# A change to a kernel

A Trainium2 kernel in Tile for eight cores. Each change is traced through the code before it is run; then its result is given, and at the end why.

## The inputs

From the reference program:

~~~python
D_MODEL = 1024
BATCH = 1
SEQ = 512
DEPTH = 1
N_META = 16
N_HEADS = 8
N_KV_HEADS = 2
HEAD_DIM = 128
Q_PER_KV = N_HEADS // N_KV_HEADS
ATTN_WIDTH = N_HEADS * HEAD_DIM
KV_WIDTH = N_KV_HEADS * HEAD_DIM
WINDOW = 128
BLOCK = 128
LRU_WIDTH = D_MODEL
LRU_BLOCKS = 8
LRU_BLOCK_DIM = LRU_WIDTH // LRU_BLOCKS
CONV_WIDTH = 4
LRU_C = 8.0
N_GROUPS = 4
EXPERTS_PER_GROUP = 4
N_EXPERTS = N_GROUPS * EXPERTS_PER_GROUP
TOP_K = 2
EXPERT_FF = 512
N_BRANCHES = 2
IN_WIDTH = ATTN_WIDTH + 2 * KV_WIDTH + 2 * LRU_WIDTH + N_BRANCHES * D_MODEL
IN_SPLITS = (ATTN_WIDTH, ATTN_WIDTH + KV_WIDTH, ATTN_WIDTH + 2 * KV_WIDTH,
             ATTN_WIDTH + 2 * KV_WIDTH + LRU_WIDTH, ATTN_WIDTH + 2 * KV_WIDTH + 2 * LRU_WIDTH)
EPS = 1e-6
NEG_INF = -1e30
kernel_name = 'hybrid_rglru_swa_hmoe_encoder_block'
~~~

The reference program's inputs, by name, type and shape, before any split over the cores:

~~~text
x: bfloat16 [1, 512, 1024]
meta_tokens: bfloat16 [16, 1024]
norm_mix_g: bfloat16 [1, 1024]
w_in: bfloat16 [1, 1024, 5632]
conv_w: bfloat16 [1, 4, 1024]
conv_b: bfloat16 [1, 1024]
lru_w_a: bfloat16 [1, 2, 8, 128, 128]
lru_b_a: bfloat16 [1, 2, 1024]
lru_w_x: bfloat16 [1, 2, 8, 128, 128]
lru_b_x: bfloat16 [1, 2, 1024]
lru_lambda: bfloat16 [1, 2, 1024]
attn_sink: bfloat16 [1, 8]
w_attn_branch: bfloat16 [1, 1024, 1024]
w_rec_branch: bfloat16 [1, 1024, 1024]
w_out: bfloat16 [1, 1024, 1024]
norm_ffn_g: bfloat16 [1, 1024]
w_group: bfloat16 [1, 1024, 4]
b_group: bfloat16 [1, 4]
w_router: bfloat16 [1, 1024, 16]
b_router: bfloat16 [1, 16]
moe_w_gate: bfloat16 [1, 16, 1024, 512]
moe_w_up: bfloat16 [1, 16, 1024, 512]
moe_w_down: bfloat16 [1, 16, 512, 1024]
final_norm_g: bfloat16 [1024]
~~~

## The kernel

This version passes the check below. Parts that the changes do not touch are left out, as marked.

~~~python
import numpy as np
from concourse import mybir
import concourse.bass as bass
from concourse.libnrt import PhysicalAddress
from concourse.replica_groups import get_dma_mask_from_physical, logical_to_physical_core_id
FP = mybir.dt.float32
BF = mybir.dt.bfloat16
AF = mybir.ActivationFunctionType
OP = mybir.AluOpType
AX = mybir.AxisListType
CORES = ("core_a", "core_b", "hbm")
NCORE = 8
D = 1024
KT = 8
T = 528
META = 16
REAL = 512
OWN = 64
EPS = 1e-6
NF = 12
def input_shard_spec():
    return {
# ... lines 23 to 34 left out
def _const_table():
    p = np.arange(128)
    tri = (p[:, None] < p[None, :]).astype(np.float64)
    sel = (p[:, None] % 16 == np.arange(16)[None, :]).astype(np.float64)
    tab = np.concatenate([tri, sel], axis=1)
    import ml_dtypes
    return tab.astype(ml_dtypes.bfloat16)
def kernel(tc, ins, outs):
# ... lines 43 to 56 left out
    ):
        def S(shape, dt, name, tag=None, bufs=None):
            if tag is None:
                return sb.tile(shape, dt, name=name)
            return sb.tile(shape, dt, name=name, tag=tag, bufs=bufs)
        def F(shape, dt, name):
            return S(shape, dt, name, tag="f", bufs=NF)
        def P1(shape, dt=FP):
            return ps1.tile(shape, dt, name="bank")
        def P2():
            return ps2.tile([128, 2, 512], FP, name="bank2")
# ... lines 68 to 81 left out
        ) as cc:
            def send(dst, src, sem, **pattern):
                inc = cc.remote_dma_broadcast_einops(dst[:], src[:], remote_sem=sem, **pattern)
                cc.wait_inc(sem, inc, acquire=[dst[:]])
            TO_OWNER = "R (S b) a f -> S (R b) a f"
            def send_cols(dst, src, sem):
                send(dst.rearrange("p r c t -> p r (c t)"), src.rearrange("p r c t -> p r (c t)"), sem,
                     rearrange="R p S f -> S p R f")
# ... lines 90 to 95 left out
            def xhalf(h):
                nc.sync.dma_start(out=xall[:, :, h * 512:(h + 1) * 512],
                                  in_=x[0, :, h * 512:(h + 1) * 512].rearrange("(i p) f -> p i f", p=128))
# ... lines 99 to 103 left out
            def wcols(name, col):
                t = S([128, KT, 128], BF, name, name, 1)
                nc.sync.dma_start(
                    out=t[:], in_=w_in[0, :, bass.ds(col, 128)].rearrange("(k p) n -> p k n", p=128))
                return t
# ... lines 109 to 124 left out
            def wfull(name, src, after=None):
                t = S([128, KT, D], BF, name, "big", 3)
                if after is not None:
                    nc.vector.tensor_copy(t[0:1, 0, 0:1], after)
                nc.sync.dma_start(out=t[:], in_=src[0, :, :].rearrange("(k p) n -> p k n", p=128))
                return t
# ... lines 131 to 133 left out
            sinkb = S([128, 1], BF, "sinkb")
            wr = S([128, KT, 20], BF, "wr")
            bb = S([OWN, 20], BF, "bb")
            nc.sync.dma_start(out=ct[:], in_=const_dram[:, :])
            nc.sync.dma_start(out=wr[:, :, 0:4], in_=ins["w_group"][0, :, :].rearrange("(k p) n -> p k n", p=128))
            nc.sync.dma_start(out=wr[:, :, 4:20], in_=ins["w_router"][0, :, :].rearrange("(k p) n -> p k n", p=128))
            nc.sync.dma_start(out=bb[:, 0:4], in_=ins["b_group"][0:1, :].broadcast_to([OWN, 4]))
            nc.sync.dma_start(out=bb[:, 4:20], in_=ins["b_router"][0:1, :].broadcast_to([OWN, 16]))
            hres = S([OWN, D], BF, "hres")
            for a in range(4):
                nc.sync.dma_start(out=hres[16 * a:16 * a + 16, :], in_=x[0, bass.ds(pid * 16 + a * 128, 16), :])
            def wpart(t, src, ks, after=None):
                if after is not None:
                    nc.vector.tensor_copy(t[0:1, ks.start, 0:1], after)
                nc.sync.dma_start(out=t[:, ks, :], in_=src.rearrange("(k p) n -> p k n", p=128)[:, ks, :])
            Wr = S([128, KT, D], BF, "Wr", "big", 3)
            wpart(Wr, ins["w_rec_branch"][0, :, :], slice(0, 2))
            PE_, ACT_, DVE_, POOL_ = (mybir.EngineType.PE, mybir.EngineType.Activation, mybir.EngineType.DVE,
                                      mybir.EngineType.Pool)
            def warm(n, lhsT, rhs):
                pw = P1([128, 512])
                for _ in range(n):
                    nc.tensor.matmul(pw[:lhsT.shape[-1], :], lhsT, rhs, start=True, stop=True)
            def halves(ap):
                return ap.rearrange("p (j n) -> p j n", j=2)
            with tc.manual_schedule(engines={PE_, ACT_, DVE_, POOL_}):
# ... lines 160 to 230 left out
                def half(i, h):
                    return xall[:, i, h * 512:(h + 1) * 512]
                def sq_act(i, h):
                    nc.scalar.activation(junk[:, 0:512], half(i, h), AF.Square, accum_out=ss[:, h, i:i + 1])
                def sq_dve(i, h):
                    nc.vector.scalar_tensor_tensor(junk2[:, 0:512], half(i, h), 1.0, half(i, h), op0=OP.mult, op1=OP.mult,
                                                   accum_out=ss[:, h, i:i + 1])
                pts = {}
                def trans(k):
                    pts[k] = P1([128, 512], BF)
                    for i in range(4):
                        nc.tensor.transpose(pts[k][:, i * 128:(i + 1) * 128], xt[i][:, k * 128:(k + 1) * 128], ident)
                def split(k):
                    split_h(k)
                    split_l(k)
                def split_h(k):
                    nc.scalar.activation(nh[k][:, META:T], pts[k][:], AF.Identity, scale=gT[:, k:k + 1])
                def split_l(k):
                    nc.vector.scalar_tensor_tensor(nl[k][:, META:T], pts[k][:], gT[:, k:k + 1], nh[k][:, META:T],
                                                   op0=OP.mult, op1=OP.subtract)
                def mm_x(k):
                    for src in (nh, nl):
                        for j in range(2):
                            nc.tensor.matmul(zx[:, j, 0:264], w_xr[:, k, :], src[k][:, j * 264:(j + 1) * 264],
                                             start=(k == 0 and src is nh), stop=(k == KT - 1 and src is nl))
                def own_copy(kk):
                    for c in range(2):
                        nc.gpsimd.tensor_copy(nown[:, c, kk, 0:128], nhl[:, c, kk, bass.ds(j_p * 128 + META, 128)])
# ... lines 259 to 273 left out
                split(1)
                nc.scalar.copy(nhl[:, 0, :, 0:META], gm[:])
                nc.vector.tensor_tensor(nhl[:, 1, :, 0:META], gm[:], nhl[:, 0, :, 0:META], op=OP.subtract)
                split(2)
# ... lines 278 to 286 left out
                pms = P1([128, 128])
                nc.tensor.matmul(pms[:META, 0:1], sel8[:], msum[:], start=True, stop=True)
                nc.vector.tensor_copy(ss[:META, 0, 4:5], pms[:META, 0:1])
                nc.vector.tensor_scalar(rinv[:], ss[:, 0, :], 1.0 / D, EPS, op0=OP.mult, op1=OP.add)
# ... lines 291 to 303 left out
                split_h(7)
                nc.scalar.copy(rhl[:, :, 0], rinv[:, 0:5])
                mm_x(4)
                nc.vector.tensor_tensor(rhl[:, :, 1], rinv[:, 0:5], rhl[:, :, 0], op=OP.subtract)
                mm_x(5)
                prt = P1([128, 128], BF)
                nc.tensor.transpose(prt[:10, :], rhl[:].rearrange("p i c -> p (i c)"), ident)
                nc.scalar.copy(rinvT[:], prt[:10, :])
                split_l(7)
                rj = S([128, 1], FP, "rj")
# ... lines 314 to 316 left out
                for i in range(4):
                    nc.tensor.matmul(pr[:, 0, i * 128:(i + 1) * 128], hot[:, i, :], rinvT[:], start=True, stop=True)
                nc.tensor.matmul(pr[:, 1, 0:META], hot[:, 4, :], rinvT[:, 0:META], start=True, stop=True)
                nc.scalar.copy(Rr[:, META:T], pr[:, 0, :])
                nc.vector.tensor_copy(Rr[:, 0:META], pr[:, 1, 0:META])
                own_copy(slice(7, 8))
# ... lines 323 to 337 left out
                for i in range(4):
                    st = S([128, 401], FP, f"st{i}", "st", 4)
                    W_ = (min(3, i + 1) - max(0, i - 1) + 1) * 128 + META
# ... lines 341 to 351 left out
                def kc(f):
                    for k in range(KT):
                        for c in range(2):
                            f(k, c, (k, c) == (0, 0), (k, c) == (KT - 1, 1))
# ... lines 356 to 362 left out
                def mm_q(ks):
                    for k in ks:
                        for src in (nh, nl):
                            nc.tensor.matmul(zq[:], w_q[:, k, :], src[k][:, META:T],
                                             start=(k == 0 and src is nh), stop=(k == KT - 1 and src is nl))
                mm_q(range(0, 5))
                nc.vector.tensor_tensor(halves(xrp[:, 2:2 + T]), zx[:, :, 0:264], halves(Rr[:]), op=OP.mult)
# ... lines 370 to 383 left out
                nc.vector.tensor_tensor(k32[:, 0:128], pk[:, 0:128], Rr[:, bass.ds(j_v * 128 + META, 128)], op=OP.mult)
                nc.scalar.copy(xch[:], xc[:])
                nc.scalar.activation(skv[:, 2, :], pv[:, 0:128], AF.Identity, scale=rj[:])
                nc.vector.tensor_copy(skv[:, 0, :], k32[:, 0:128])
# ... lines 388 to 396 left out
                for g in range(4):
                    pg = P2()
                    for src in (xch, xcl):
                        for j in range(2):
                            nc.tensor.matmul(pg[:, j, 0:264], lw[:, g, :], src[:, j * 264:(j + 1) * 264],
                                             start=src is xch, stop=src is xcl)
                    t = F([128, T], FP, f"tau{g}")
                    bcol = (g // 2) if g % 2 == 0 else 2 + g // 2
# ... lines 405 to 431 left out
                def mm_y(ks):
                    for k in ks:
                        for src in (nh, nl):
                            nc.tensor.matmul(zy[:], w_yr[:, k, :], src[k][:, META:T],
                                             start=(k == 0 and src is nh), stop=(k == KT - 1 and src is nl))
                mm_y(range(0, 6))
                pvm = ps2.tile([META, 2, 128], BF, name="bank2")
# ... lines 439 to 471 left out
                def by_owner(ap):
                    return ap.rearrange("p (a s b) -> p s a b", s=8, b=16)
                def owners(t, c, a0=0, a1=4):
                    return t[:, :, c, 16 * a0:16 * a1].rearrange("p s (a b) -> p s a b", b=16)
# ... lines 476 to 478 left out
                def scores(i):
# ... lines 480 to 492 left out
                    W_ = nk + META
                    bs = 0 if i == 3 else 16 + boff
                    nc.vector.scalar_tensor_tensor(st[:, 0:W_], ps[:, 0:W_], scale, bias[:, bs:bs + W_],
                                                   op0=OP.mult, op1=OP.add)
                    mx = S([128, 4], FP, f"mx{i}")
                    nc.vector.tensor_reduce(mx[:, 0:1], st[:, 0:W_ + 1], axis=AX.X, op=OP.max)
                    nc.vector.tensor_scalar(mx[:, 1:2], mx[:, 0:1], -1.0, None, op0=OP.mult)
                    nc.scalar.activation(st[:, 0:W_ + 1], st[:, 0:W_ + 1], AF.Exp, bias=mx[:, 1:2], accum_out=mx[:, 2:3])
                    segs = [(ko + s * 128, 128) for s in range(nb_)] + [(mo, META)]
                    return st, mx, segs, b0, nb_
                def recip(i):
                    mx = pend[i][1]
                    nc.vector.reciprocal(mx[:, 3:4], mx[:, 2:3])
                def scale_p(i, st, mx, segs, b0, nb_):
                    W_ = nb_ * 128 + META
                    nc.scalar.activation(st[:, 0:W_], st[:, 0:W_], AF.Identity, scale=mx[:, 3:4])
                def probs(i, st, mx, segs, b0, nb_):
                    pT = P1([128, 4, 128])
                    Ph = S([128, 4, 128], BF, f"Ph{i}", "Ph", 2)
                    Pl = S([128, 4, 128], BF, f"Pl{i}", "Pl", 2)
                    for si, (so, sn) in enumerate(segs):
                        nc.tensor.transpose(pT[:sn, si, :], st[:, so:so + sn], idf[:])
                    nc.scalar.copy(Ph[:, 0:nb_, :], pT[:, 0:nb_, :])
                    nc.scalar.copy(Ph[:META, nb_, :], pT[:META, nb_, :])
                    nc.vector.tensor_tensor(Pl[:, 0:nb_, :], pT[:, 0:nb_, :], Ph[:, 0:nb_, :], op=OP.subtract)
                    nc.vector.tensor_tensor(Pl[:META, nb_, :], pT[:META, nb_, :], Ph[:META, nb_, :], op=OP.subtract)
                    return Ph, Pl
                def weigh(i, PP, st, mx, segs, b0, nb_):
                    if i % 2 == 0:
                        po_t[i // 2] = P1([128, 256])
                    po = po_t[i // 2][:, (i % 2) * 128:(i % 2) * 128 + 128]
                    nseg = len(segs)
                    full = [(n, si) for n in range(3) for si in range(nseg - 1)] + [(n, nseg - 1) for n in range(3)]
                    for n, si in full:
                        cp, cv = combos[n]
                        so, sn = segs[si]
                        vv = (vm[:, 0, :], vm[:, 1, :]) if si == nseg - 1 else (kv[:, b0 + si, 2, :], kv[:, b0 + si, 3, :])
                        nc.tensor.matmul(po, vv[cv], PP[cp][:sn, si, :], start=(n, si) == full[0], stop=(n, si) == full[-1])
                def attn_out(n):
                    src = by_owner(po_t[n][:])
                    h_, l_ = owners(sA, 0, 2 * n, 2 * n + 2), owners(sA, 1, 2 * n, 2 * n + 2)
                    nc.scalar.copy(h_, src)
                    nc.vector.tensor_tensor(l_, src, h_, op=OP.subtract)
                sG = S([128, 8, 2, 64], FP, "sG", "sg", 1)
                zg = []
                def gate(c, ks):
                    if not zg:
                        zg.append(P2())
                    for k in ks:
                        for src in (nh, nl):
                            nc.tensor.matmul(zg[0][:, c, :], w_g[:, k, c, :], src[k][:, META:T],
                                             start=(k == 0 and src is nh), stop=(k == KT - 1 and src is nl))
                zr = [F([128, REAL], FP, f"zr{c}") for c in range(2)]
                def gate_r(c):
                    nc.vector.tensor_tensor(zr[c][:], zg[0][:, c, :], Rr[:, META:T], op=OP.mult)
                def gate_act(c):
                    nc.scalar.activation(owners(sG, c), by_owner(zr[c][:]), AF.Tanh, scale=0.5)
                pend = [scores(0)]
                pxr = P1([128, 8, 64], BF)
                for k in range(KT):
                    nc.tensor.transpose(pxr[:, k, :], hres[:, k * 128:(k + 1) * 128], ident[:OWN, :OWN])
                xTo = S([128, 8, 64], BF, "xTo")
                nc.scalar.copy(xTo[:], pxr[:])
                mm_y(range(6, KT))
                y = F([128, REAL], FP, "y")
                nc.vector.tensor_tensor(y[:], zy[:], Rr[:, META:T], op=OP.mult)
                y2 = F([128, REAL], FP, "y2")
                nc.gpsimd.tensor_tensor(y2[:], y[:], y[:], op=OP.mult)
                nc.gpsimd.tensor_scalar(y2[:], y2[:], 0.044715, 1.0, op0=OP.mult, op1=OP.add)
                nc.gpsimd.tensor_tensor(y2[:], y2[:], y[:], op=OP.mult)
                pend.append(scores(1))
                hs = []
                def decay_in(dr, eng):
                    eng.tensor_tensor(tp_t[dr][:], tp_t[dr][:], ix_t[dr][:], op=OP.mult)
                def recur(dr):
                    a, u = a_t[dr], tp_t[dr]
                    h = F([128, T], FP, f"hd_scan{dr}")
                    if dr == 0:
                        nc.vector.tensor_tensor_scan(h[:], a[:], u[:], 0.0, op0=OP.mult, op1=OP.add)
                    else:
                        nc.vector.tensor_tensor_scan(h[:, ::-1], a[:, ::-1], u[:, ::-1], 0.0, op0=OP.mult, op1=OP.add)
                    hs.append(h)
                decay_in(0, nc.vector)
                recip(0)
                scale_p(0, *pend[0])
                pend.append(scores(2))
                recip(1)
                scale_p(1, *pend[1])
                recur(0)
                nc.scalar.activation(y2[:], y2[:], AF.Tanh, scale=0.7978845608028654)
                pend.append(scores(3))
                decay_in(1, nc.gpsimd)
                yg = F([128, REAL], FP, "yg")
                nc.gpsimd.tensor_tensor(yg[:], y2[:], y[:], op=OP.mult)
                nc.gpsimd.tensor_tensor(yg[:], yg[:], y[:], op=OP.add)
                gate(0, range(0, 4))
                recip(2)
                recur(1)
                recip(3)
                P_0 = probs(0, *pend[0])
                scale_p(2, *pend[2])
                scale_p(3, *pend[3])
                rec = F([128, REAL], FP, "rec")
                nc.vector.tensor_tensor(rec[:], hs[0][:, META:T], hs[1][:, META:T], op=OP.add)
                gate(0, range(4, KT))
                P_1 = probs(1, *pend[1])
                rg = F([128, REAL], FP, "rg")
                nc.vector.scalar_tensor_tensor(rg[:], rec[:], 0.5, yg[:], op0=OP.mult, op1=OP.mult)
                gate(1, range(0, 2))
                weigh(0, P_0, *pend[0])
                P_2 = probs(2, *pend[2])
                sB = S([128, 8, 2, 64], BF, "sB")
                nc.scalar.copy(owners(sB, 0), by_owner(rg[:]))
                nc.vector.tensor_tensor(owners(sB, 1), by_owner(rg[:]), owners(sB, 0), op=OP.subtract)
                send_cols(dB, sB[:], cc.sems[1])
                Wg = [S([128, KT, 512], BF, f"Wg{e}", tag, 1) for e, tag in ((0, "wg0"), (1, "xx"))]
                wpart(Wg[0], ins["moe_w_gate"][0, 0, :, :], slice(0, 4), sB[0:1, 7, 1, 0:1])
                wpart(Wg[0], ins["moe_w_gate"][0, 0, :, :], slice(4, 8), sB[0:1, 7, 1, 0:1])
                weigh(1, P_1, *pend[1])
                P_3 = probs(3, *pend[3])
                gate(1, range(2, 4))
                weigh(2, P_2, *pend[2])
                weigh(3, P_3, *pend[3])
                gate(1, range(4, KT))
                attn_out(0)
                attn_out(1)
                send_cols(dA, sA[:], cc.sems[0])
                wpart(Wg[1], ins["moe_w_gate"][0, 1, :, :], slice(0, 4), sA[0:1, 7, 1, 63:64])
                gate_r(0)
                gate_r(1)
                gate_act(0)
                gate_act(1)
                nc.scalar.activation(prime[:, 2:3], sG[:, 0, 1, 0:1], AF.Sqrt, bias=epsb[:], scale=0.0)
                send_cols(dG, sG[:], cc.sems[2])
                wpart(Wg[1], ins["moe_w_gate"][0, 1, :, :], slice(4, 8), sG[0:1, 7, 1, 63:64])
            def moe(name, src, k, n, tag, bufs, after=None, eng=nc.vector):
                t = S([128, 2, k, n], BF, name, tag, bufs)
                for e in range(2):
                    if after is not None:
                        eng.tensor_copy(t[0:1, e, 0, 0:1], after)
                    nc.sync.dma_start(out=t[:, e, :, :], in_=src[0, e, :, :].rearrange("(k p) n -> p k n", p=128))
                return [t[:, 0, :, :], t[:, 1, :, :]]
            HV = (slice(0, 4), slice(4, 8))
            def mm64(pp, W, hl, ms, ks, fresh=True):
                for m in ms:
                    for k in ks:
                        for c in range(2):
                            nc.tensor.matmul(pp[m // 4][:, m % 4, :], W[:, k, m * 128:(m + 1) * 128], hl[:, k, c, :],
                                             start=fresh and m % 4 == 0 and k == 0 and c == 0,
                                             stop=m % 4 == 3 and k == KT - 1 and c == 1)
            def banks64():
                return [P1([128, 4, 64]), P1([128, 4, 64])]
            def gain(j, n=OWN):
                return g23[:, j, :].rearrange("p (k o) -> p k o", o=1).broadcast_to([128, KT, n])
            with tc.manual_schedule(engines={PE_, ACT_, DVE_, POOL_}):
                pa = banks64()
                mm64(pa, Wr, dB, range(8), range(KT))
                pb = banks64()
                mm64(pb, Wa, dA, range(8), range(KT))
                m2 = F([128, 8, 64], FP, "m2")
                m1 = F([128, 8, 64], FP, "m1")
                mhl = S([128, 8, 2, 64], BF, "mhl", "w_k", 1)
                for n, hv in enumerate(HV):
                    nc.vector.scalar_tensor_tensor(m2[:, hv, :], dG[:, hv, 1, :], 1.0, pa[n][:], op0=OP.add, op1=OP.mult)
                Wu = moe("Wu", ins["moe_w_up"], KT, 512, "zz", 1, m2[0:1, 0, 0:1])
                pd = [P2()[:, 0, 0:256].rearrange("p (m c) -> p m c", m=4) for _ in HV]
                for n, hv in enumerate(HV):
                    nc.tensor.matmul(pd[n], ident2[:], xTo[:, hv, :], start=True, stop=False)
                for n, hv in enumerate(HV):
                    nc.vector.scalar_tensor_tensor(m1[:, hv, :], dG[:, hv, 0, :], 1.0, pb[n][:], op0=OP.add, op1=OP.mult)
                    nc.vector.tensor_add(m1[:, hv, :], m1[:, hv, :], m2[:, hv, :])
                    nc.scalar.copy(mhl[:, hv, 0, :], m1[:, hv, :])
                    nc.vector.tensor_tensor(mhl[:, hv, 1, :], m1[:, hv, :], mhl[:, hv, 0, :], op=OP.subtract)
                    if n == 0:
                        for m in range(8):
                            mm64(pd, Wo, mhl, (m,), range(0, 4), False)
                mm64(pd, Wo, mhl, range(0, 4), range(4, KT), False)
                mm64(pd, Wo, mhl, range(4, 8), range(4, KT), False)
                nc.gpsimd.memset(xb[0:OWN, 2:4, :], 0.0)
                u = F([128, 8, 64], FP, "un")
                uh = S([128, 8, 64], BF, "uh")
                ul = S([128, 8, 64], BF, "ul")
                nb = S([OWN, D], BF, "nb", "w_v", 1)
                sq2 = F([128, 8, 64], BF, "sq2")
                ppr = P1([128, 512])
                plg = P1([128, 512])
                def hidden(n):
                    hv = HV[n]
                    nc.vector.tensor_tensor(u[:, hv, :], pd[n], ghalf[:, hv].rearrange(
                        "p (k o) -> p k o", o=1).broadcast_to([128, 4, OWN]), op=OP.mult)
                    nc.scalar.copy(uh[:, hv, :], u[:, hv, :])
                    nc.scalar.activation(sq2[:, hv, :], pd[n], AF.Square, scale=0.5)
                def sumsq(n):
                    for k in range(4 * n, 4 * n + 4):
                        nc.tensor.matmul(ppr[:OWN, 0:1], sq2[:, k, :], onesb[:, 0:1], start=k == 0, stop=k == KT - 1)
                def turn(n):
                    ptn = P1([128, 512], BF)
                    for k in range(4):
                        nc.tensor.transpose(ptn[:OWN, k * 128:(k + 1) * 128], uh[:, 4 * n + k, :], ident)
                    return ptn
                def logits(n):
                    for k in range(4 * n, 4 * n + 4):
                        for c in (uh, ul):
                            nc.tensor.matmul(plg[:OWN, 0:20], c[:, k, :], wr[:, k, :], start=k == 0 and c is uh,
                                             stop=k == KT - 1 and c is ul)
                def low(n):
                    nc.vector.tensor_tensor(ul[:, HV[n], :], u[:, HV[n], :], uh[:, HV[n], :], op=OP.subtract)
                incs = []
                def half(n):
                    ch = slice(n * 512, n * 512 + 512)
                    incs.append(cc.remote_dma_broadcast_einops(
                        nall[:, :, ch], nb[:, ch], remote_sem=cc.sems[3],
                        repeat="R (a b) f -> S (R b) a f", sizes=dict(a=4, b=16)))
                hidden(0)
                pt0 = turn(0)
                hidden(1)
                nc.vector.tensor_copy(nb[:, 0:512], pt0[:OWN, :])
                half(0)
                low(0)
                sumsq(0)
                pt1 = turn(1)
                sumsq(1)
                low(1)
                rt = S([OWN, 2], FP, "rt")
                nc.scalar.activation(rt[:, 0:1], ppr[:OWN, 0:1], AF.Sqrt, bias=epsb[:OWN, :], scale=1.0 / D)
                nc.vector.reciprocal(rt[:, 1:2], rt[:, 0:1])
                r2 = rt[:, 1:2]
                nc.scalar.copy(nb[:, 512:1024], pt1[:OWN, :])
                logits(0)
                logits(1)
                half(1)
                cc.wait_inc(cc.sems[3], sum(incs), acquire=[nall])
                warm(8, uh[:, 7, :], Wg[1][:, 0, :])
                L_ = S([OWN, 20], FP, "L")
                nc.vector.scalar_tensor_tensor(L_[:], plg[:OWN, 0:20], r2, bb[:], op0=OP.mult, op1=OP.add)
                tk = S([OWN, 16], FP, "tk")
                BIG = 1e30
                sel1 = S([OWN, 17], FP, "sel1")
                nc.gpsimd.tensor_copy(sel1[:, 16:17], r2)
                nc.vector.tensor_reduce(tk[:, 0:1], L_[:, 0:4], axis=AX.X, op=OP.max)
                gpen = S([OWN, 4], FP, "gpen")
                nc.vector.tensor_scalar(gpen[:], L_[:, 0:4], tk[:, 0:1], -BIG, op0=OP.is_lt, op1=OP.mult)
                nc.vector.tensor_scalar(tk[:, 1:2], tk[:, 0:1], -1.0, None, op0=OP.mult)
                E1 = S([OWN, 4, 4], FP, "E1")
                nc.vector.tensor_tensor(E1[:], L_[:, 4:20].rearrange("p (g e) -> p g e", g=4),
                                        gpen[:].rearrange("p (g o) -> p g o", o=1).broadcast_to([OWN, 4, 4]), op=OP.add)
                E1f = E1[:].rearrange("p g e -> p (g e)")
                h1hl = S([128, 2, 8, 64], BF, "h1hl", "w_k", 1)
                def low_of(n):
                    nc.vector.scalar_tensor_tensor(h1hl[:, 1, HV[n]], pd[n], 0.5, h1hl[:, 0, HV[n]],
                                                   op0=OP.mult, op1=OP.subtract)
                for n, hv in enumerate(HV):
                    nc.scalar.activation(h1hl[:, 0, hv], pd[n], AF.Identity, scale=0.5)
                gexp = S([OWN, 4], FP, "gexp")
                nc.scalar.activation(gexp[:], L_[:, 0:4], AF.Exp, bias=tk[:, 1:2], accum_out=tk[:, 2:3])
                top = S([OWN, 8], FP, "top")
                nc.vector.max(out=top[:], in_=E1f)
                nc.vector.tensor_scalar(sel1[:, 0:16], E1f, top[:, 1:2], 0.5, op0=OP.is_ge, op1=OP.mult)
                send(gall, sel1, cc.sems[4], repeat="R (a b) f -> S (R b) a f", sizes=dict(a=4, b=16))
                nc.vector.tensor_tensor(tk[:, 3:4], top[:, 0:1], top[:, 1:2], op=OP.subtract)
                nc.scalar.activation(tk[:, 4:5], tk[:, 3:4], AF.Tanh, scale=0.5)
                gA1 = S([OWN, 16], FP, "gA1")
                nc.vector.scalar_tensor_tensor(gA1[:], E1f, top[:, 0:1], sel1[:, 0:16], op0=OP.is_ge, op1=OP.subtract)
                low_of(0)
                low_of(1)
                warm(3, uh[:, 6, :], Wg[1][:, 0, :])
                pyT = {}
                TQ = (slice(0, 32), slice(32, 64))
                def base(q):
                    if q == 0:
                        pyT[q] = [P2(), P2()]
                        pyT["s"] = [pyT[q][0][:, 1, :], pyT[q][1][:, 1, :]]
                        pyT[q] = [t[:, 0, 0:128].rearrange("p (m c) -> p m c", m=4) for t in pyT[q]]
                    else:
                        pyT[q] = [P1([128, 4, 32])[:], P1([128, 4, 32])[:]]
                    for n, hv in enumerate(HV):
                        for c in range(2):
                            nc.tensor.matmul(pyT[q][n], ident, h1hl[:, c, hv, TQ[q]], start=c == 0, stop=False)
                msk = S([128, 4, 2], BF, "msk")
                nc.vector.tensor_scalar(msk[:], gall[:, :, bass.ds(pid_v * 2, 2)], 0.0, None, op0=OP.is_gt)
                far = S([128, 4, 2], FP, "far")
                nc.vector.tensor_scalar(far[:], gall[:, :, bass.ds(pid_v * 2, 2)], 0.0, 10000.0, op0=OP.is_le, op1=OP.mult)
                nc.vector.reciprocal(tk[:, 5:6], tk[:, 2:3])
                gts = S([OWN, 16], FP, "gts")
                nc.vector.scalar_tensor_tensor(gA1[:], gA1[:], tk[:, 4:5], sel1[:, 0:16], op0=OP.mult, op1=OP.add)
                nc.vector.tensor_scalar(gts[:], gA1[:], tk[:, 5:6], None, op0=OP.mult)
                send(wall, gts, cc.sems[12], repeat="R (a b) f -> S (R b) a f", sizes=dict(a=4, b=16))
                gh = S([128, 4, 2], FP, "gh")
                nc.gpsimd.tensor_scalar(gh[:], wall[:, :, bass.ds(pid_p * 2, 2)], 0.5, None, op0=OP.mult)
                ppos = P1([128, 4, 2])
                for a in range(4):
                    for b in range(a + 1):
                        nc.tensor.matmul(ppos[:, a, :], tri if b == a else onesb[:], msk[:, b, :], start=b == 0, stop=b == a)
                base(0)
                warm(1, uh[:, 5, :], Wg[1][:, 0, :])
                pos = S([128, 4, 2], FP, "pos")
                nc.vector.tensor_tensor(pos[:], far[:], ppos[:], op=OP.add)
                Wd = moe("Wd", ins["moe_w_down"], 4, D, "big", 3, pos[0:1, 0, 0:1], nc.gpsimd)
            cb = S([128, 4, D], BF, "cb", "big", 3)
            cmax = S([1, 1], mybir.dt.int32, "cmax")
            def count():
                mall = S([128, 4, 16], BF, "mall")
                nc.vector.tensor_scalar(mall[:], gall[:, :, 0:16], 0.0, None, op0=OP.is_gt)
                pcn = P1([128, 512])
                for a in range(4):
                    nc.tensor.matmul(pcn[0:1, 0:16], onesb[:, 0:1], mall[:, a, :], start=a == 0, stop=a == 3)
                nc.vector.tensor_reduce(cmax[:], pcn[0:1, 0:16], axis=AX.X, op=OP.max)
            def moe_pass(n):
                tg = f"_{n}"
                ps_ = pos
                if n:
                    ps_ = S([128, 4, 2], FP, "pos" + tg)
                    nc.vector.tensor_scalar(ps_[:], pos[:], -128.0 * n, None, op0=OP.add)
                Pm = F([128, 4, 2, 128], BF, "Pm" + tg)
                Pg = F([128, 4, 2, 128], BF, "Pg" + tg)
                for e in range(2):
                    for a in range(4):
                        nc.vector.tensor_scalar(Pm[:, a, e, :], iota[:], ps_[:, a, e:e + 1], gall[:, a, 16:17],
                                                op0=OP.is_equal, op1=OP.mult)
                for e in range(2):
                    for a in range(4):
                        nc.gpsimd.tensor_scalar(Pg[:, a, e, :], iota[:], ps_[:, a, e:e + 1], gh[:, a, e:e + 1],
                                                op0=OP.is_equal, op1=OP.mult)
                XT = S([128, 2, 8, 128], BF, "XT" + tg, "sg", 1)
                for e in range(2):
                    for j in range(2):
                        px = P1([128, 4, 128])
                        for a in range(4):
                            for jj in range(4):
                                dt_ = 4 * j + jj
                                nc.tensor.matmul(px[:, jj, :], nall[:, a, dt_ * 128:(dt_ + 1) * 128],
                                                 Pm[:, a, e, :], start=a == 0 and jj == 0, stop=a == 3 and jj == 3)
                        if j == 0:
                            nc.scalar.copy(XT[:, e, 0:4, :], px[:])
                        else:
                            nc.vector.tensor_copy(XT[:, e, 4:8, :], px[:])
                if n == 0:
                    count()
                hds = []
                for e in range(2):
                    pg, pu = P1([128, 4, 128]), P1([128, 4, 128])
                    for W, dst in ((Wg[e], pg), (Wu[e], pu)):
                        for m in range(4):
                            for k in range(KT):
                                nc.tensor.matmul(dst[:, m, :], W[:, k, m * 128:(m + 1) * 128],
                                                 XT[:, e, k, :], start=k == 0, stop=k == KT - 1)
                    hd = S([128, 4, 128], BF, f"hd{e}" + tg, f"hd{e}", 1)
                    th = F([128, 4, 128], FP, f"th{e}" + tg)
                    nc.scalar.activation(th[:], pg[:], AF.Tanh, scale=0.5)
                    nc.vector.scalar_tensor_tensor(th[:], th[:], 1.0, pg[:], op0=OP.add, op1=OP.mult)
                    nc.vector.tensor_tensor(hd[:], th[:], pu[:], op=OP.mult)
                    hds.append(hd)
                nc.scalar.activation(prime[:, 1:2], th[:, 0, 0:1], AF.Sqrt, bias=epsb[:], scale=0.0)
                if n == 0:
                    holder.append(nc.values_load(cmax[:], min_val=0, max_val=REAL))
                GT, Y = [], []
                for e in range(2):
                    ptg = P1([128, 4, 128], BF)
                    for a in range(4):
                        nc.tensor.transpose(ptg[:, a, :], Pg[:, a, e, :], ident)
                    gte = S([128, 4, 128], BF, f"GT{e}" + tg, f"GT{e}", 1)
                    nc.scalar.copy(gte[:], ptg[:])
                    GT.append(gte)
                for e in range(2):
                    ye = F([128, D], BF, f"Y{e}" + tg)
                    for h in range(2):
                        py = P1([128, 512])
                        for m in range(4):
                            nc.tensor.matmul(py[:], hds[e][:, m, :], Wd[e][:, m, h * 512:(h + 1) * 512],
                                             start=m == 0, stop=m == 3)
                        if h == 0:
                            nc.scalar.copy(ye[:, 0:512], py[:])
                        else:
                            nc.vector.tensor_copy(ye[:, 512:1024], py[:])
                    Y.append(ye)
                for a in range(4):
                    for h in range(2):
                        ch = slice(h * 512, h * 512 + 512)
                        pc = P1([128, 512])
                        for e in range(2):
                            nc.tensor.matmul(pc[:], GT[e][:, a, :], Y[e][:, ch], start=e == 0, stop=e == 1)
                        if n > 1:
                            nc.vector.tensor_tensor(cb[:, a, ch], cb[:, a, ch], pc[:], op=OP.add)
                        elif h == 1:
                            nc.scalar.copy(cb[:, a, ch], pc[:])
                        else:
                            nc.vector.tensor_copy(cb[:, a, ch], pc[:])
            of = [S([32, D], BF, f"of{q}", ("w_xr", "w_q")[q], 1) for q in range(2)]
            def exchange(dst, s):
                for q in range(2):
                    inc = 0
                    for a in (2 * q, 2 * q + 1):
                        inc += cc.remote_dma_broadcast_einops(dst[:, a:a + 1, :], cb[:, a:a + 1, :],
                                                              remote_sem=cc.sems[s + q], rearrange=TO_OWNER)
                    cc.wait_inc(cc.sems[s + q], inc, acquire=[dst[:, 2 * q:2 * q + 2, :]])
            def finish(parts, tg):
                v2 = S([128, 2, 8, 32], BF, "v2" + tg, "w_yr", 1)
                sq3 = F([128, 2, 8, 32], BF, "sq3" + tg)
                r3 = S([32, 2, 2], FP, "r3" + tg)
                pss, pf = {}, {}
                def total(q):
                    for m in range(8):
                        for a in range(2):
                            for n, cd in enumerate(parts):
                                nc.tensor.matmul(pyT[q][m // 4][:, m % 4, a * 16:(a + 1) * 16],
                                                 cd[:, 2 * q + a, m * 128:(m + 1) * 128], sel, start=False,
                                                 stop=m % 4 == 3 and a == 1 and n == len(parts) - 1)
                def squared(q, n):
                    nc.scalar.activation(sq3[:, q, HV[n]], pyT[q][n], AF.Square)
                def scaled(q, n):
                    nc.vector.tensor_tensor(v2[:, q, HV[n]], pyT[q][n], gain(1, 32)[:, HV[n], :], op=OP.mult)
                def rows(q):
                    pss[q] = pyT["s"][q]
                    for k in range(KT):
                        nc.tensor.matmul(pss[q][:32, 0:1], sq3[:, q, k, :], onesb[:, 0:1], start=k == 0, stop=k == KT - 1)
                    nc.scalar.activation(r3[:, q, 0:1], pss[q][:32, 0:1], AF.Sqrt, bias=epsb[:32, :], scale=1.0 / D)
                    nc.vector.reciprocal(r3[:, q, 1:2], r3[:, q, 0:1])
                def turned(q):
                    pf[q] = [P1([128, 384], BF), P1([128, 640], BF)]
                    for k in range(KT):
                        n, c = (0, k) if k < 3 else (1, k - 3)
                        nc.tensor.transpose(pf[q][n][:32, c * 128:(c + 1) * 128], v2[:, q, k, :], ident)
                def gather(q):
                    r = r3[:, q, 1:2]
                    nc.scalar.activation(of[q][:, 0:384], pf[q][0][:32, :], AF.Identity, scale=r)
                    nc.vector.tensor_scalar(of[q][:, 384:1024], pf[q][1][:32, :], r, None, op0=OP.mult)
                with tc.manual_schedule(engines={PE_, ACT_, DVE_, POOL_}):
                    total(0)
                    base(1)
                    for q in range(2):
# ... lines 923 to 946 left out
            exchange(cd, 5)
            with tc.If(holder[0] > 128, preferred_fallthrough_block=False, label="more") as more:
                for n in range(1, 4):
                    moe_pass(n)
# ... lines 951 to 953 left out
                inc = cc.remote_dma_broadcast_einops(wall[:], gts[:], remote_sem=cc.sems[13],
                                                     repeat="R (a b) f -> S (R b) a f", sizes=dict(a=4, b=16))
                cc.wait_inc(cc.sems[13], inc, acquire=[wall[:]], block_collective=True)
                to_root()
            with more.Else():
# ... lines 959 to 966 left out
~~~

## The check

Each version is built for the chip and then run in the instruction-level simulator with its race detector on. The run must end, and the outputs must be finite and agree with the reference within bounds. A version can fail by a data race, a semaphore race, a deadlock, NaN or inf, wrong values, a read of memory that it has not written, or a refusal by the build. The simulator fills memory that was never written with NaN and refuses most reads of bytes that still belong to an earlier tile. Tile gives a tile its slot at its first write; tiles of one tag take their slots in the order in which the code first writes them, while other ready work may be reordered; a deadlock over slots is found when the kernel is built.

## Change 1, to the kernel above

~~~diff
--- before.py
+++ after.py
@@ -690,11 +690,10 @@
                     for k in range(4):
                         nc.tensor.transpose(ptn[:OWN, k * 128:(k + 1) * 128], uh[:, 4 * n + k, :], ident)
                     return ptn
-                def logits(n):
+                def logits(n, c, first=False, last=False):
                     for k in range(4 * n, 4 * n + 4):
-                        for c in (uh, ul):
-                            nc.tensor.matmul(plg[:OWN, 0:20], c[:, k, :], wr[:, k, :], start=k == 0 and c is uh,
-                                             stop=k == KT - 1 and c is ul)
+                        nc.tensor.matmul(plg[:OWN, 0:20], c[:, k, :], wr[:, k, :], start=first and k == 4 * n,
+                                         stop=last and k == 4 * n + 3)
                 def low(n):
                     nc.vector.tensor_tensor(ul[:, HV[n], :], u[:, HV[n], :], uh[:, HV[n], :], op=OP.subtract)
                 incs = []
@@ -710,16 +709,18 @@
                 half(0)
                 low(0)
                 sumsq(0)
+                logits(0, uh, True)
                 pt1 = turn(1)
+                logits(1, uh)
                 sumsq(1)
+                logits(0, ul)
+                logits(1, ul, False, True)
                 low(1)
+                nc.vector.tensor_copy(nb[:, 512:1024], pt1[:OWN, :])
                 rt = S([OWN, 2], FP, "rt")
                 nc.scalar.activation(rt[:, 0:1], ppr[:OWN, 0:1], AF.Sqrt, bias=epsb[:OWN, :], scale=1.0 / D)
                 nc.vector.reciprocal(rt[:, 1:2], rt[:, 0:1])
                 r2 = rt[:, 1:2]
-                nc.scalar.copy(nb[:, 512:1024], pt1[:OWN, :])
-                logits(0)
-                logits(1)
                 half(1)
                 cc.wait_inc(cc.sems[3], sum(incs), acquire=[nall])
                 warm(8, uh[:, 7, :], Wg[1][:, 0, :])
~~~

### Trace

1. The diff, hunk by hunk.
 - Hunk 1: `logits(n)` becomes `logits(n, c, first=False, last=False)`. One call covers four k of one half and one of `uh` / `ul`. It touches the `plg` bank (tag `bank`, pool `ps1`), `uh`, `ul`, `wr`, and the start and stop flags.
 - Hunk 2a: four `logits` calls are placed around `turn(1)` and `sumsq(1)`, the last two before `low(1)`. This touches the PE order and the first-write order of `plg` and `pt1`.
 - Hunk 2b: the evacuation of `pt1` into `nb[:, 512:1024]` moves from `nc.scalar.copy` to `nc.vector.tensor_copy`, now ahead of `rt`.
 - Hunk 2c: the old copy and the calls `logits(0)`, `logits(1)` before `half(1)` go away.

2. Flags of the `plg` group. Are they still one start and one stop?
 - `logits(0, uh, True)`: k = 0 has `start=first and k == 4 * n`, True; k = 1, 2, 3 have False. Stop is False throughout.
 - `logits(1, uh)`: k = 4..7, no start, no stop.
 - `logits(0, ul)`: k = 0..3; `first` is False, so k = 0 does not start again.
 - `logits(1, ul, False, True)`: k = 4..7, stop at k = 7.
 That is 16 matmuls, as before, with one start at the first issued. The Trainium skill's PSUM page says a `first_mm` matmul clears the bits of its whole bank on the quadrants it writes. Later matmuls without it overwrite where a bit is clear and add where it is set. All 16 write `plg[:OWN, 0:20]`, so the flags are consistent.

3. Does another group's start clear the `plg` bits midway? Between the calls come `turn(1)`, which writes `pt1`, and `sumsq(1)`, which writes `ppr[:OWN, 0:1]`. Each is a separate `P1` tile, and two live PSUM tiles never share a bank. `sumsq(0)` starts at k = 0, and `sumsq(1)` only continues, with its stop at k = 7. Nothing here breaks the group.

4. Slots of tag `bank`. Previously the first writes ran `pt0`, `ppr`, `pt1`, `plg`; now they run `pt0`, `ppr`, `plg`, `pt1`. The number of tiles is the same. The four earlier tiles `pa` and `pb` are read out by the `m2` and `m1` instructions on the vector engine, ahead of `hidden(0)`. `pt0` is read by `nc.vector.tensor_copy(nb[:, 0:512], pt0[:OWN, :])`, which does not depend on `plg` or `pt1`. The pool's count is in the left-out lines, but the set waiting for slots is the same four tiles. `warm(8, ...)` takes the next slot after them, and `pt0` can be free by then. No cycle appears.

5. Operands, for every call: who writes the bytes?
 - `uh[:, 0:4]`: `hidden(0)`, by `nc.scalar.copy(uh[:, hv, :], u[:, hv, :])`, ahead of every call.
 - `uh[:, 4:8]`: `hidden(1)`, which stands before the first `nb` copy and so before `logits(1, uh)`.
 - `ul[:, 0:4]`: `low(0)`, which stands after `half(0)` and before `logits(0, ul)`.
 - `wr`: the two DMAs into columns 0:4 and 4:20, early in the kernel.
 - `ul[:, 4:8]`: the only writer is `nc.vector.tensor_tensor(ul[:, HV[n], :], u[:, HV[n], :], uh[:, HV[n], :], op=OP.subtract)` with n = 1, that is `low(1)`.
 The new order reads:
 `logits(0, ul)`
 `logits(1, ul, False, True)`
 `low(1)`
 So the reader precedes the only writer of half 1.

6. Could the framework still put `low(1)` first? Tile derives dependencies from the order in which the code makes the accesses. At `logits(1, ul, ...)`, the access history of `ul` holds one write, `low(0)` on `[:, 0:4, :]`. The read of `[:, 4:8, :]` therefore meets no write to wait for. The later `low(1)` becomes a write after a read, so it waits for these matmuls. The block is also inside `tc.manual_schedule(engines={PE_, ACT_, DVE_, POOL_})`. The dependency pins the wrong order: on every schedule the matmuls come first. This is an ordered pair, so it is not a data race.

7. What do the bytes hold? `ul = S([128, 8, 64], BF, "ul")` takes no tag, so it goes through `sb.tile(shape, dt, name=name)` under its own name and shares no tag with an earlier printed tile. `low(0)` is its first write and gives it its slot. Half 1, per partition 4 * 64 * 2 = 512 bytes, is then allocated and unwritten. A memset or any other writer of `ul` is absent from the printed block; the only memset there is `xb[0:OWN, 2:4, :]`. By hand for k = 4: the stationary operand is `ul[:, 4, :]`, [128, 64], all unwritten, and the output is `plg[:OWN, 0:20]`. k = 5, 6 and 7 do the same. The memory holds the NaN fill, so every row of `plg` would become NaN.

8. Downstream, were the run to go on. `L_` is formed from `plg[:OWN, 0:20]`, then `tk`, `E1`, `top` and `sel1`, which is sent to all cores. `gall`, `msk` and `pos` follow. The NaN is in the routing of every token, so no later step masks it. `low(1)` fills half 1 after its last reader, and no later line reads `ul`.

9. The moved evacuation. Is `nc.vector.tensor_copy(nb[:, 512:1024], pt1[:OWN, :])` legal? It reads bf16 from PSUM and writes bf16 to SBUF with one PSUM input, and the first half does the same with `pt0`. The skill's PSUM page allows VectorE to read any dtype at a multiple of its element size. `half(1)` reads `nb[:, 512:1024]` after this write, and the wait total `sum(incs)` still covers the two sends. This part closes.

10. The neighbours. `rt` reads `ppr` after `sumsq(1)`. `L_` reads `plg` after the last matmul. The removed calls carried no explicit waits, and `half(1)` with its `cc.wait_inc` is kept. These close.

11. Weighing. Flags, banks, slots and the `nb` copy hold. One fault is certain on every schedule: `logits(1, ul, False, True)` reads `ul[:, 4:8, :]` before `low(1)`, its only writer. It is met at the matmul with k = 4, before any output exists. The cause is a read of never-written memory, and NaN in `plg` is its consequence, so E is the near alternative if the fill is only noticed as a value. The forecast is a failure by a read of unwritten memory.

Verdict before the run: it reads memory that it has not written, or goes out of bounds (chance of passing: 2 in 100).

### Result

The version read memory that it had not written, or went out of bounds.

~~~text
concourse.bass_interp.WorkerFailure: Worker process crashed during simulation: 1 (exit code 1), 2 (exit code 1), 3 (exit code 1), 4 (exit code 1), 5 (exit code 1), 6 (exit code 1), 7 (exit code 1), 8 (exit code 1)
Worker 1 raised RuntimeError: Attempt to read data for sbuf tensor ul_1249 (id: 127) accessed memory that's uninitialized
(The other workers' errors are in this exception's `raised`, and on stderr.)
~~~

## Trying a fix

Step 5 of the trace found this fault: `logits(1, ul, False, True)` precedes `low(1)`, the only writer of `ul[:, 4:8, :]`. The message's `ul_1249` is that tile, and worker 1's uninitialized read is its half 1. The repair puts `low(1)` ahead of that call and keeps the split.

~~~diff
--- before.py
+++ after.py
@@ -715,6 +715,6 @@
                 sumsq(1)
                 logits(0, ul)
+                low(1)
                 logits(1, ul, False, True)
-                low(1)
                 nc.vector.tensor_copy(nb[:, 512:1024], pt1[:OWN, :])
                 rt = S([OWN, 2], FP, "rt")
~~~

With `low(1)` traced first, the matmuls for k = 4 to 7 wait for its write, and `hidden(1)` has already filled `u` and `uh` for that half. The `plg` group keeps 16 matmuls with one start and one stop. No tile is added, and the first-write order is unchanged by the patch. What remains is the order `plg` before `pt1` over a slot count that is not printed, and the changed order of the fp32 sums; both weigh little. Chance of passing: 93 in 100.

The patched version passed the check.

The run confirms that the patched version passes in the simulator; it was not run on a chip. The patch cures the fault: the matmuls of `logits(1, ul, False, True)` now wait for `low(1)`, an order that their data requires. It gives up no part of the change: the four separate `logits` calls and the vector copy into `nb` stay. No run tested either of those alone.

## Why change 1 failed

The rule that decides comes from the stated check, which refuses a read of memory that was never written. Before the change, `low(1)` stood above both `logits(0)` and `logits(1)`, so every read of `ul` had its write to wait for.

A chip would be harmed too. By the code, the stationary operand would hold whatever SBUF contained, and its product is added into `plg`, which sets the routing; no later line corrects it. How wrong the numbers would be was not run.

The trace in hindsight. Steps 5 to 7 decided it, and they hold: they matched each half of `ul` to its writer, showed that the recorded order makes `low(1)` a write after the read, and found no other printed writer. The message does not name the instruction, so k = 4 in step 11 stays likely. Step 8 goes too far: `sel1`, `msk` and `far` are made by comparisons, which need not pass a NaN on; by the code the NaN would still reach `gts` by arithmetic, from `L_` through the `Exp` sum in `tk[:, 2:3]` and its reciprocal `tk[:, 5:6]`. Step 4 rested partly on the pool's count, which is left out. The doubts closed in steps 2, 3, 4 and 9 about flags, banks, slots and the vector copy into `nb` agree with the run of the patched version, which keeps all those lines; this settles them for the simulator only.

To carry over. When a loop over operands is split into separate calls that are moved earlier, check for each call and each half of the buffer that its writer stands above it in the code, since Tile orders accesses by code order and a later writer is made to wait for the read.
